# A change to a kernel

A Trainium2 kernel in raw Bass. Each change is traced through the code before it is run; then its result is given, and at the end why.

## The inputs

From the reference program:

~~~python
D_MODEL = 1024
BATCH = 1
SEQ = 1024
DEPTH = 1
N_MEM = 256
D_FF = 2816
D_POOL = 512
POOL_WINDOWS = (2, 4, 8, 16)
N_POOL_GROUPS = len(POOL_WINDOWS)
POOL_GROUP = D_POOL // N_POOL_GROUPS
D_SSM = 256
SSM_GROUP = 16
N_SSM_GROUPS = D_SSM // SSM_GROUP
SSM_STATE = 64
N_XHEADS = 4
XHEAD_DIM = D_MODEL // N_XHEADS
D_IN = D_POOL + D_SSM + 2 * D_MODEL
EPS = 1e-6
kernel_name = "hybrid_pool_s5_gated_encoder_layer"
~~~

The reference program's inputs, by name, type and shape:

~~~text
x: float32 [1, 1024, 1024]
mem: float32 [1, 256, 1024]
ffn1_norm: float32 [1, 1024]
ffn1_w_gate: float32 [1, 1024, 2816]
ffn1_w_up: float32 [1, 1024, 2816]
ffn1_w_down: float32 [1, 2816, 1024]
mix_norm: float32 [1, 1024]
w_in: float32 [1, 1024, 2816]
pool_w: float32 [1, 4, 128, 128]
pool_scale: float32 [1, 512]
w_pool_proj: float32 [1, 512, 1024]
ssm_a_re: float32 [1, 2, 16, 64]
ssm_a_im: float32 [1, 2, 16, 64]
ssm_log_dt: float32 [1, 2, 16]
ssm_b_re: float32 [1, 2, 16, 64, 16]
ssm_b_im: float32 [1, 2, 16, 64, 16]
ssm_c_re: float32 [1, 2, 16, 16, 64]
ssm_c_im: float32 [1, 2, 16, 16, 64]
ssm_d: float32 [1, 256]
w_glu_val: float32 [1, 256, 1024]
w_glu_gate: float32 [1, 256, 1024]
w_mix_out: float32 [1, 1024, 1024]
xattn_norm: float32 [1, 1024]
mem_norm: float32 [1, 1024]
w_q: float32 [1, 1024, 1024]
w_kv: float32 [1, 1024, 2048]
w_xo: float32 [1, 1024, 1024]
ffn2_norm: float32 [1, 1024]
ffn2_w_gate: float32 [1, 1024, 2816]
ffn2_w_up: float32 [1, 1024, 2816]
ffn2_w_down: float32 [1, 2816, 1024]
final_norm: float32 [1024]
~~~

## The kernel

This version passes the check below. Parts that the changes do not touch are left out, as marked.

~~~python
import numpy as np
import concourse.bass as bass
from concourse import mybir
from contextlib import ExitStack
F32 = mybir.dt.float32
F32R = mybir.dt.float32r
ALU = mybir.AluOpType
ACT = mybir.ActivationFunctionType
AX = mybir.AxisListType.X
P = 128
D = 1024
L = 1024
KT = D // P
HALF = 512
F_FF = 2816
FT = F_FF // P
N_MEM = 256
HEADS = 4
HD = D // HEADS
# ... lines 20 to 22 left out
HG = 16
# ... lines 24 to 26 left out
PAIRS = G // 2
# ... lines 28 to 30 left out
RING = 6
KV_BUFFER = (0, 1, 2, 3, 0, 1, 2, 3, 0, 1, 2, 4, 0, 1, 2, 4)
KP, FP, MP = KT // 2, FT // 2, KT // 2
# ... lines 34 to 46 left out
GU_N = 7 * FT
# ... lines 48 to 53 left out
DN = (((0,), 0, (((0, 1), 1), ((1, 1), 1)), 2),
# ... lines 55 to 62 left out
DN_N = len(DN) * FP
DN_STEPS, DN_BANKS, DN_EVACS = len(DN) * (FP - 1), len(DN) * MP, DN_TARGETS[-1] * MP
LAST_STEPS, LAST_SUMS, LAST_SPREAD, LAST_ROOT = 4, 1, 3, 73
LAST_ODD, LAST_ODD_ADDS = (58, 59, 60, 62), (63, 64, 66)
# ... lines 67 to 73 stand in the diff
        for i in range(7):
            if f == 0:
                uses += [("turn", TURN_AT.index((n, i)))] if (n, i) in TURN_AT else []
                uses += [("kern", KERN_AT.index((n, i)))] if (n, i) in KERN_AT else []
            else:
                uses += [("sums",)] if (n, i) == SUMS_AT else [("spread", 0), ("spread", 1)] if (n, i) == SPREAD_AT else []
# ... lines 80 to 86 left out
        self.sem, self.n = sem, 0
    def add(self, k=1):
# ... lines 89 to 94 left out
        self.kind, self.key, self.halves, self.raw = kind, key, halves, raw
        self.landed, self.load_after, self.after, self.part = [], 0, [], 0
# ... lines 97 to 108 left out
def weight_plan():
    ops, holder = [], [None] * RING
# ... lines 111 to 118 left out
        op.after = [holder[h].release for h in op.halves if holder[h]]
# ... lines 120 to 126 left out
        after = sorted({x for r in raw for x in last_read[r] if x})
        for r in raw:
            landed[r] += 16 * loads
        return after, [(r, landed[r]) for r in raw]
# ... lines 131 to 180 left out
    return ops
def build(nc, a):
    ctx = ExitStack()
    with ctx:
        def sem(name):
            return ctx.enter_context(nc.semaphore(name))
        def tensors(where, specs):
# ... lines 188 to 196 stand in the diff
                                                     ("nidx", [P, NC], F32), ("turn8", [P, COLS], F32)])
        pscale, m8, dskip, edge, eye = tensors(ctx, [
            ("pscale", [P, 4], F32), ("m8", [P, COLS], F32), ("dskip", [2 * HG, PAIRS], F32),
            ("edge", [P, 4, 2, PAD], F32), ("eye", [2 * HG, HG], F32)])
        stat, norm, mem_rows = tensors(ctx, [("stat", [P, 2, 4, 4], F32), ("norm", [P, 4, L // P], F32),
                                             ("mem_rows", [P, N_MEM // P], F32)])
        with ExitStack() as v:
            mem_t, mem_sq, mem_g, start_room, mem_n = tensors(v, [
                ("mem_t", [P, KT, N_MEM], F32), ("mem_sq", [P, KT, N_MEM], F32), ("mem_g", [P, KT, N_MEM], F32),
                ("start_room", [P, 3 * KT * N_MEM], F32), ("mem_n", [P, KT, N_MEM], F32)])
        with ExitStack() as v:
            xb_hi, xb_lo, f_g, raw2 = tensors(v, [
# ... lines 209 to 252 left out
        ps = [ctx.enter_context(nc.psum_tensor(f"ps{i}", [P, 2, HALF], F32)) for i in range(4)]
# ... lines 254 to 260 left out
        d_act = scratch("d_act", (len(DN), FP, P, HALF))
# ... lines 262 to 278 left out
        s_msq, s_total, s_fac, s_fsp, s_mg, s_mn, s_xn = (sem(n) for n in
# ... lines 280 to 290 left out
        s_yst, s_yld = [sem("y_stored0"), sem("y_stored1")], sem("y_loaded")
        s_k_in, s_v_in = [sem("k_loaded0"), sem("k_loaded1")], [sem("v_loaded0"), sem("v_loaded1")]
        s_final, s_out = sem("out_half_final"), sem("out_stored")
# ... lines 294 to 300 stand in the diff
             "b_lo_written", "squared", "squares_added"))
        s_diag, s_spread, s_rn = sem("diag_written"), sem("norm_spread"), sem("norm_kept")
        s_gcopy, s_gadd, s_gate, s_silu, s_act, s_actst, s_act_g, s_gstore = (sem(n) for n in
# ... lines 304 to 309 left out
        sums = ps[3]
# ... lines 311 to 354 left out
        def ffn_bank(f, *use):
            r = BANK_AT[f][use] % 8
            pair = (finished["pairs", f] + 2 * f + r // 2) % 4
            return ps[pair if f else FIRST_PAIRS[pair]][:, r % 2]
# ... lines 359 to 403 left out
        def v_out(t):
            return xt_hi[:, 2 * t:2 * t + 2, KP - 2], xt_lo[:, 2 * t:2 * t + 2, KP - 2]
        def kv_home(u):
            return (raw[:, 0], raw[:, 1], acc[:], start_room[:, KV_ROOM:KV_ROOM + D], sq[:])[KV_BUFFER[u]]
        def key_bank(j):
            return (ps[3][:, 0], ps[3][:, 1], ps[2][:, 0], ps[2][:, 1])[j]
        def last_bank(c, k):
            return ffn_bank(1, "dn", 5, 2 * (1 - c) + k)
# ... lines 412 to 417 stand in the diff
            if j == 2 * HEADS - 2:
                return [k[:].rearrange("p a b n -> p a (b n)") for k in (k_hi, k_lo)]
            return pt_hi[:], pt_lo[:]
        @block.tensor
        def _(pe):
# ... lines 423 to 426 left out
            def mm(out, lhsT, rhs, start, stop, done=False, signal=None):
# ... lines 428 to 431 left out
                elif signal:
                    ins.then_inc(signal, 1)
# ... lines 434 to 452 left out
            def wait_dve():
                pe.wait_ge(s_d2p, ready.add())
# ... lines 455 to 487 left out
            def spread(width):
# ... lines 489 to 495 left out
            def ffn(f):
# ... lines 497 to 530 left out
                def gu_pass(op, bank, kp):
# ... lines 532 to 535 left out
                    last = kp == KP - 1
# ... lines 537 to 539 left out
                def wait_b_low(kp):
                    pe.wait_ge(s_xb_lo, 2 * (KP * f + kp + 1))
                def wait_t_low(kp):
                    pe.wait_ge(s_xt_lo, 2 * (KP * f + kp + 1))
# ... lines 544 to 549 left out
                if combined_first(f, 0):
# ... lines 551 to 558 left out
                    for kp in range(KP):
                        pe.wait_ge(s_xb_lo, 2 * KP * 2 + kp + 1)
# ... lines 561 to 572 left out
                for n in range(1, FT):
                    for i, name in enumerate(GU_ORDER):
# ... lines 575 to 579 left out
                        if f == 1 and (n, i) == SUMS_AT:
                            wait_bank("sums")
                            pe.wait_ge(s_sqadd, KT - 1)
                            for c in range(L // P):
                                ins = nc.tensor.matmul(ffn_bank(f, "sums")[:, c:c + 1], acc[:, c * P:(c + 1) * P],
                                                       ones[:, 0:1], start=True, stop=True)
# ... lines 586 to 591 stand in the diff
                                mm(ffn_bank(f, "spread", c), ones_r[:], diag_hi[:, at], True, False)
                                mm(ffn_bank(f, "spread", c), ones_r[:], diag_lo[:, at], False, True,
                                   signal=s_spread if c else None)
                        wait_bank("gu", n, i)
                        wait_low(op)
                        for kp in range(KP):
                            gu_pass(op, ffn_bank(f, "gu", n, i), kp)
                def dn_pass(op, d, mp):
# ... lines 600 to 606 left out
                    mm(bank, w_lo[:, h, mp], ahi, False, end,
                       signal=s_dbank if end else s_dstep if mp == MP - 1 else None)
                apart = DN_N - LAST_STEPS if f else DN_N
                for d in range(apart):
# ... lines 611 to 613 left out
                    for mp in range(MP):
                        if d % FP == 0:
                            wait_bank("dn", d // FP, mp)
                        dn_pass(op, d, mp)
                if f:
                    ops = [next(passes) for _ in range(LAST_STEPS)]
# ... lines 620 to 629 left out
            def last_sums(c):
# ... lines 631 to 636 left out
                if c == 0:
                    pe.wait_ge(s_bsq, KT + 3 * MP)
                    pe.wait_ge(s_fac, 3)
# ... lines 640 to 643 left out
            def last_spread(c):
                pe.wait_ge(s_fac, 4 - c)
# ... lines 646 to 653 left out
                nc.tensor.matmul(last_bank(c, 1), ones_r[:], diag_lo[:, 0:HALF], start=False, stop=True).then_inc(s_fsp, 1)
# ... lines 655 to 890 left out
            assert next(passes, None) is None
        @block.sync
        def _(sp):
# ... lines 894 to 901 stand in the diff
            def act_load(f, s, c):
                k0, k1 = ACT_CHUNKS[c]
                t, k = act_home(s, k0)
                arrived, _ = acts_arrived(f, s, k0)
                sp.dma_start(t[:, k:k + k1 - k0], d_act[DN[s][3], k0:k1].rearrange("k p x -> p k x")).then_inc(arrived, 16)
            def before_down(f, d):
                if d == 0:
                    act_store(f, FP - 2)
                for s, first, emptied in ((2, 6, None), (3, 16, None), (4, 26, 0), (5, 40, 2), (6, 51, 3)):
                    if d == first and emptied is None:
                        sp.wait_ge(s_gstep, GU_N * (f + 1))
                    elif d == first:
                        sp.wait_ge(s_a_lo, DN_N * f + FP * (emptied + 1))
                    if first <= d < first + 2 * len(ACT_CHUNKS) and (d - first) % 2 == 0:
                        act_load(f, s, (d - first) // 2)
            def room(op):
                for by, count in op.load_after:
                    sp.wait_ge(s_w_low[by], count)
            def load_kv(u):
                b = KV_BUFFER[u]
                before = [p for p in range(u) if KV_BUFFER[p] == b]
                if before:
                    sp.wait_ge(s_kvused, before[-1] + 1)
                elif b == 4:
                    sp.wait_ge(s_fsp, 2)
                sp.dma_start(kv_home(u), a["kv"][u]).then_inc(s_kvraw[b], 16)
            def load_x(m):
                sp.dma_start(h[:, m], a["x"][m]).then_inc(s_x[m], 16)
            def store_values():
                sp.wait_ge(s_vlo, 2)
                for d, t in ((d_kv_hi, xt_hi), (d_kv_lo, xt_lo)):
                    sp.dma_start(d[1].rearrange("p (j c) -> p j c", j=4), t[:, :, KP - 2].bitcast(F32)).then_inc(s_vstore, 16)
            def store_keys(j):
                sp.wait_ge(s_klo, j + 1)
# ... lines 936 to 938 left out
            sp.dma_start(gains[:], a["gains"]).then_inc(s_gains, 16)
            sp.dma_start(mem_t[:], a["mem"]).then_inc(s_mem, 16)
            load_kv(0)
            load_x(0)
            sp.dma_start(start_room[:, 0:n_prep], a["prep"]).then_inc(s_pl, 16)
# ... lines 944 to 950 left out
            for op in plan:
                if op.kind == "unit":
                    room(op)
                    sp.dma_start(raw_half(op.raw[0]), a["weights"][op.key]).then_inc(raw_landed[op.raw[0]], 16)
                elif op.kind == "gu":
# ... lines 956 to 958 left out
                    if n == 1:
                        if f == 0:
# ... lines 961 to 967 left out
                            sp.wait_ge(s_kvused, 2 * KT - 2)
                        else:
                            sp.wait_ge(s_prod, finished["w_xo"])
# ... lines 971 to 974 left out
                    if f == 0 and n == FT - 1:
                        sp.wait_ge(s_tabst, 64)
                        sp.wait_ge(s_fstore, 32)
                        sp.wait_ge(s_kstore, 32)
                        for m in range(KT):
                            sp.dma_start(h[:, m], a["x"][m]).then_inc(s_xre, 16)
# ... lines 981 to 984 left out
                else:
# ... lines 986 to 988 left out
                    for k, b in enumerate(DN[s][0][:2]):
                        sp.dma_start(raw_part(op, k), a[f"dn{f + 1}"][b, kp]).then_inc(raw_landed[op.landed[0][0]], 16)
            second = [m for m in range(KT) if m not in POOL_SECOND]
            for k, m in enumerate(second):
                sp.wait_ge(s_final, k + 1)
                sp.dma_start(a["out"][m, :, HALF:L], h[:, m, HALF:L]).then_inc(s_out, 16)
            for k, m in enumerate(POOL_SECOND):
                sp.wait_ge(s_pfinal, k + 1)
                sp.dma_start(a["out"][m, :, HALF:L], h[:, m, HALF:L]).then_inc(s_out, 16)
            for k, m in enumerate(m for m in range(KT) if m not in POOL_FIRST):
                sp.wait_ge(s_final, len(second) + k + 1)
                sp.dma_start(a["out"][m, :, 0:HALF], h[:, m, 0:HALF]).then_inc(s_out, 16)
            sp.wait_ge(s_out, 16 * 2 * KT)
        @block.gpsimd
        def _(pool):
# ... lines 1004 to 1007 left out
            def low(op, src):
# ... lines 1009 to 1011 left out
                add(lo, src, hi.bitcast(F32), op=ALU.subtract).then_inc(s_w_low["pool"], 1)
            def unit(op):
# ... lines 1014 to 1023 left out
                nc.gpsimd.tensor_scalar(hi, src, 1.0, 0.0, ALU.mult, ALU.add).then_inc(s_w_hi, 1)
                pool.wait_ge(s_w_hi, op.high)
                add(lo, src, hi.bitcast(F32), op=ALU.subtract).then_inc(s_w_low["pool"], 1)
            def product(ops):
                by = {op.key[3]: op for op in ops}
                b = [raw_block(ops[0], k) for k in range(4)]
# ... lines 1030 to 1032 left out
                def lower(name):
                    low(by[name], b[block_of(by[name])])
                late = ops[0].key[:2] == (1, 1)
# ... lines 1036 to 1041 stand in the diff
                if combined_first(*ops[0].key[:2]):
                    lower("s1")
                    pool.wait_ge(s_w_low["pool"], by["s1"].low[1])
                    total(b[2], b[2], b[0])
                    lower("s2")
                    pool.wait_ge(s_w_low["pool"], by["s2"].low[1])
                    pool.wait_ge(s_w_sum, n_sum + 1)
                    total(b[2], b[2], b[3], ALU.subtract)
                    lower("s3")
                    lower("w22")
                    pool.wait_ge(s_w_low["pool"], by["w22"].low[1])
                    pool.wait_ge(s_w_sum, n_sum + 2)
                    total(b[3], b[3], b[1])
                    pool.wait_ge(s_w_sum, n_sum + 3)
                    total(b[2], b[2], b[3])
# ... lines 1057 to 1070 stand in the diff
                    pool.wait_ge(s_w_sum, n_sum + 1)
                    total(b[2], b[0], b[3], ALU.subtract)
                    pool.wait_ge(s_w_low["pool"], by["w12"].low[1])
                    total(b[1], b[1], b[0])
                    lower("w22")
                    lower("s3")
                    lower("s4")
            def down(ops):
                def total(op):
                    w = DN[op.key[1]][0]
                    if len(w) > 1:
                        landed(op)
                        add(raw_part(op, 0), raw_part(op, 0), raw_part(op, 1),
                            op=ALU.add if w[2] > 0 else ALU.subtract).then_inc(s_w_sum, 1)
# ... lines 1085 to 1093 left out
            def tt(out, x, y, op=ALU.mult, tally=small):
                link(add(out, x, y, op=op), tally)
            def ts(out, x, s1, s2=0.0, op0=ALU.mult, op1=ALU.add, tally=small):
                link(nc.gpsimd.tensor_scalar(out, x, s1, s2, op0, op1), tally)
# ... lines 1098 to 1155 left out
            for c, tiles in ((1, POOL_SECOND), (0, POOL_FIRST)):
                pool.wait_ge(s_rows, 2 - c)
                at = slice(c * HALF, (c + 1) * HALF)
                for m in tiles:
                    add(h[:, m, at], h[:, m, at], pool_factors(c), op=ALU.mult).then_inc(s_pfinal, 1)
        @block.scalar
        def _(act):
            from_dve, to_dve = Tally(s_d2a), Tally(s_a2d)
            def wait_dve():
                act.wait_ge(s_d2a, from_dve.add())
# ... lines 1166 to 1181 left out
            def root(n=L // P):
                one(norm[:, 1, 0:n], norm[:, 0, 0:n], ACT.Sqrt)
# ... lines 1184 to 1197 left out
            nc.scalar.activation(m8[:], PL["dtar"], ACT.Exp, scale=float(T))
            nc.scalar.activation(k_mag, k_mag, ACT.Exp)
            nc.scalar.activation(PL["s"], PL["rr"], ACT.Sin)
# ... lines 1201 to 1211 stand in the diff
                else:
                    for r, count in op.landed:
                        act.wait_ge(raw_landed[r], count)
                for name, count in op.after:
                    act.wait_ge(released[name], count)
                src = raw_block(op, block_of(op)) if op.kind == "gu" else raw_part(op, 0)
                nc.scalar.activation(w_hi[:, op.halves[0]].rearrange("p k c -> p (k c)"), src, ACT.Copy).then_inc(s_w_high, 1)
            def ffn(f, gi, weights_at, beside=lambda n, i: None, next_hi=None):
                ops = ffn_ops[f]
                gain = lambda m: gains[:, gi, m:m + 1]
                two = lambda t: t.rearrange("p (c x) -> p c x", c=2)
# ... lines 1223 to 1228 left out
                def opening_raw():
                    for k in range(KP):
                        for j in range(2):
# ... lines 1232 to 1235 left out
                            nc.scalar.activation(X[j][:], h[:, m], ACT.Copy, scale=gain(m)).then_inc(s_xf, 1)
                            splits(("tile", m))
                        for j in range(2):
                            act.wait_ge(s_xd, 4 * (KP * f + k) + 2 * j + 2)
                            nc.scalar.activation(xt_hi[:, 2 * j:2 * j + 2, k], two(X[j]), ACT.Copy).then_inc(s_xt_hi, 1)
                        splits(("kp", k))
                        if k < KP - 1:
                            act.wait_ge(s_xt_lo, 2 * (KP * f + k + 1))
                            square(2 * k, sq if k else acc)
                            square(2 * k + 1, rn)
                            splits(("squares", k))
# ... lines 1247 to 1256 stand in the diff
                def block(k, b):
                    m, at = 2 * k + (b > 0), slice(HALF, L) if b == 2 else slice(0, HALF)
                    nc.scalar.activation(xb_hi[:, b, k], h[:, m, at], ACT.Copy, scale=gain(m)).then_inc(s_xb_hi, 1)
                def keys_high(j):
                    act.wait_ge(s_kvused, KT + 2 * j + 2)
                    nc.scalar.activation(k_out(j)[0], key_bank(j), ACT.Copy).then_inc(s_khi, 1)
                def values_high(t):
                    act.wait_ge(s_kvused, KT)
                    act.wait_ge(s_total, 2)
                    nc.scalar.activation(v_out(t)[0], ps[t][:], ACT.Copy, scale=mem_rows[:, t:t + 1]).then_inc(s_vhi, 1)
                def b_high(k):
                    act.wait_ge(s_xn, 2 * k + 2)
                    nc.scalar.activation(xb_hi[:, 0, k], h[:, 2 * k, 0:HALF], ACT.Copy).then_inc(s_xb_hi, 1)
                    nc.scalar.activation(xb_hi[:, 1:3, k], two(h[:, 2 * k + 1]), ACT.Copy).then_inc(s_xb_hi, 1)
                def t_high(k):
                    for j in range(2):
                        act.wait_ge(s_xd, 4 * k + 2 * j + 2)
                        nc.scalar.activation(xt_hi[:, 2 * j:2 * j + 2, k], two(h[:, 2 * k + j]), ACT.Copy).then_inc(s_xt_hi, 1)
                def opening_normalised():
                    act.wait_ge(s_fsp, 2)
                    act.wait_ge(s_pd, 3)
                    nc.scalar.activation(rn[:, 0:N_KEPT], start_room[:, KEPT_AT:KEPT_AT + N_KEPT], ACT.Copy).then_inc(s_kept, 1)
# ... lines 1279 to 1296 left out
                    act.wait_ge(s_xt_lo, 2 * KP)
# ... lines 1298 to 1300 left out
                else:
                    opening_raw()
                def copy(dst, n, i):
# ... lines 1304 to 1318 stand in the diff
                            copy(F[0][:, C1], 0, 1)
                        if combined_first(f, n) and i == 4:
# ... lines 1321 to 1334 stand in the diff
                            silu(n // 2, 1 - i)
# ... lines 1336 to 1342 stand in the diff
                for d in range(DN_N):
                    if d + 4 < DN_N:
                        act_high(f, d + 4)
                    if GU_N + d + 6 < len(ops):
                        block_high(ops[GU_N + d + 6])
# ... lines 1348 to 1360 left out
                else:
                    for c, tiles in ((1, POOL_SECOND), (0, POOL_FIRST)):
                        for m in tiles:
                            at = slice(c * HALF, (c + 1) * HALF)
                            nc.scalar.activation(h[:, m, at], h[:, m, at], ACT.Copy, scale=gains[:, 5, m:m + 1]).then_inc(s_scaled, 1)
# ... lines 1366 to 1375 left out
            def factor_rows(c):
                act.wait_ge(s_fsp, 3 if c else 5)
                nc.scalar.activation(pool_factors(c), last_bank(1, c), ACT.Copy).then_inc(s_rows, 1)
            def first_acts(f, i):
                last = GU_N * f + 7 * (FT - 1)
                for at, s, c in ((1, 0, 0), (1, 0, 1), (1, 0, 2), (1, 0, 3), (2, 0, 4), (2, 1, 0), (2, 1, 1),
                                 (7, 1, 2), (7, 1, 3), (7, 1, 4)):
                    if at == i:
                        act.wait_ge(s_gstep, last + i)
                        act.wait_ge(s_gstore, 32 * (FP - 1) * (f + 1))
# ... lines 1386 to 1391 left out
            def finish_half(d):
                if d in LAST_ODD:
                    q = LAST_ODD.index(d)
                    act.wait_ge(s_bgo, KT + q + 1)
                    if q == 0:
                        act.wait_ge(s_a_lo, DN_N + FP * 4)
                    if q == 3:
                        act.wait_ge(s_badd, KT - 2 + 1)
                    nc.scalar.activation((acc[:], rn[:], f_g[:, 0], rn[:])[q], h[:, 2 * q + 1], ACT.Square).then_inc(s_bsq, 1)
# ... lines 1401 to 1588 left out
            def softmax(j):
                wait_dve()
                pair = finished_product("scores", j)
                for t in range(4):
                    run(prob[:, j % 2, t], pair[:, t // 2, (t % 2) * N_MEM:(t % 2 + 1) * N_MEM], ACT.Exp,
                        last=(t == 3), bias=stat[:, j % 2, 1, t:t + 1], scale=HD ** -0.5, accum_out=stat[:, j % 2, 2, t:t + 1])
# ... lines 1595 to 1622 left out
        def _(dve):
            step, prod, free = Tally(s_dve), Tally(s_prod), Tally(s_free)
            to_act, from_act, to_pe = Tally(s_d2a), Tally(s_a2d), Tally(s_d2p)
# ... lines 1626 to 1644 left out
            def tt(out, x, y, op=ALU.mult, tally=step):
                link(v.tensor_tensor(out, x, y, op), tally)
            def ts(out, x, s1, s2=None, op0=ALU.mult, op1=None, tally=step):
                if op1 is None:
                    link(v.tensor_scalar(out, x, s1, None, op0), tally)
                else:
                    link(v.tensor_scalar(out, x, s1, s2, op0, op1), tally)
            def stt(out, x, s, y, op0, op1, tally=step):
                link(v.scalar_tensor_tensor(out=out, in0=x, scalar=s, in1=y, op0=op0, op1=op1), tally)
            def cp(out, x, tally=step):
                link(v.tensor_copy(out, x), tally)
# ... lines 1656 to 1661 left out
            def cosine(c):
                tt(c, c, c)
                ts(c, c, -2.0, 1.0, ALU.mult, ALU.add)
            def mean_square(sums, n, tally=to_act):
                dve.wait_ge(s_norm, norms.add())
                ts(norm[:, 0, 0:n], sums[:, 0:n], 1.0 / D, EPS, ALU.mult, ALU.add, tally=tally)
            def factor_columns(n, signal=None, tally=step):
                x, root, y, z = (norm[:, k, 0:n] for k in range(4))
# ... lines 1670 to 1682 stand in the diff
                y, z = factor_columns(n)
                cp(norm_hi[:, 0:n], y)
                tt(z, y, norm_hi[:, 0:n].bitcast(F32), ALU.subtract)
                eye_n = ident[:].unsqueeze(1).to_broadcast([P, n, P])
                tt(diag_hi[:, 0:w].rearrange("p (c t) -> p c t", c=n), eye_n,
                   norm_hi[:, 0:n].bitcast(F32).unsqueeze(2).to_broadcast([P, n, P]))
                ins = v.tensor_tensor(diag_lo[:, 0:w].rearrange("p (c t) -> p c t", c=n), eye_n,
                                      z.unsqueeze(2).to_broadcast([P, n, P]), ALU.mult)
                if signal:
                    ins.then_inc(signal, 1)
                else:
                    link(ins, to_pe)
# ... lines 1695 to 1705 left out
            v.memset(rn[:, 0:HALF], 0.0).then_inc(s_zeros, 1)
            dve.wait_ge(s_gains, 16)
            dve.wait_ge(s_mem, 16)
            for k in range(KT):
                v.tensor_scalar(mem_g[:, k], mem_t[:, k], gains[:, 3, k:k + 1], None, ALU.mult).then_inc(s_mg, 1)
# ... lines 1711 to 1727 left out
                add_x(m)
            n = L // P
            mean_square(sums[:, 1], n)
# ... lines 1731 to 1741 stand in the diff
                tt(re, re, tmp, ALU.subtract)
            def complex_mult_im(im, ar, ai, br, bi, tmp, tally=step, neg=False):
                tt(im, ar, bi)
                tt(tmp, ai, br)
                if neg:
                    stt(im, im, -1.0, tmp, ALU.mult, ALU.subtract, tally=tally)
# ... lines 1748 to 1863 left out
            def opening(spare, evacuate):
                cp(spare, wait_product(), tally=free)
# ... lines 1866 to 1870 left out
            def ffn(f, gi, new=None, behind=lambda n: None, next_lo=None):
                adds = Tally(s_gadd)
                adds.n = gadds_before(f, 0)
                C0, C1 = slice(0, HALF), slice(HALF, L)
                two = lambda t: t.rearrange("p (c x) -> p c x", c=2)
                def tile(m):
# ... lines 1877 to 1887 stand in the diff
                    v.scalar_tensor_tensor(out=y[:, C1], in0=x[:, C0], scalar=-1.0, in1=y[:, C1],
                                           op0=ALU.mult, op1=ALU.subtract).then_inc(s_xd, 1)
                    dve.wait_ge(s_xd, count + 3)
                    v.scalar_tensor_tensor(out=y[:, C0], in0=y[:, C1], scalar=-1.0, in1=y[:, C0],
                                           op0=ALU.mult, op1=ALU.subtract).then_inc(s_xd, 1)
                def x_sums_low(k, x, y):
                    for j, src in enumerate((x, y)):
                        dve.wait_ge(s_xt_hi, 2 * (KP * f + k) + j + 1)
                        v.tensor_tensor(xt_lo[:, 2 * j:2 * j + 2, k], two(src), xt_hi[:, 2 * j:2 * j + 2, k].bitcast(F32),
                                        ALU.subtract).then_inc(s_xt_lo, 1)
                def add_squares(m):
                    dve.wait_ge(s_sq, KT * f + m + 1)
                    if m:
                        v.tensor_tensor(acc[:], acc[:], (sq, rn)[m % 2][:], ALU.add).then_inc(s_sqadd, 1)
                        dve.wait_ge(s_sqadd, m)
                def x_low(k, b):
                    m, at = 2 * k + (b > 0), C1 if b == 2 else C0
                    dve.wait_ge(s_xb_hi, 2 * KP * f + (2 * KP + k if b == 2 else 2 * k + b) + 1)
                    v.scalar_tensor_tensor(out=xb_lo[:, b, k], in0=h[:, m, at], scalar=gains[:, gi, m:m + 1],
                                           in1=xb_hi[:, b, k].bitcast(F32), op0=ALU.mult, op1=ALU.subtract).then_inc(s_xb_lo, 1)
                def b_low(k):
                    for j in range(2):
# ... lines 1910 to 1915 left out
                        v.tensor_tensor(out, x, hi.bitcast(F32), ALU.subtract).then_inc(s_xb_lo, 1)
                def keys_low(j):
                    dve.wait_ge(s_khi, j + 1)
                    hi, lo = k_out(j)
                    v.tensor_tensor(lo, key_bank(j), hi.bitcast(F32), ALU.subtract).then_inc(s_klo, 1)
                def values_low(t):
                    dve.wait_ge(s_vhi, t + 1)
                    hi, lo = v_out(t)
                    v.scalar_tensor_tensor(out=lo, in0=ps[t][:], scalar=mem_rows[:, t:t + 1], in1=hi.bitcast(F32),
                                           op0=ALU.mult, op1=ALU.subtract).then_inc(s_vlo, 1)
# ... lines 1926 to 1931 stand in the diff
                        if k < KP - 1:
                            add_squares(2 * k)
                            add_squares(2 * k + 1)
                    for k in range(KP):
                        x_low(k, 0)
                        x_low(k, 1)
                    for k in range(KP):
                        x_low(k, 2)
                def opening_normalised():
                    xs = lambda k: (h[:, 2 * k], h[:, 2 * k + 1])
                    dve.wait_ge(s_fsp, 2)
                    factor = ps[2][:].rearrange("p c n -> p (c n)")
                    for m in range(KT):
                        v.scalar_tensor_tensor(out=h[:, m], in0=h[:, m], scalar=gains[:, gi, m:m + 1], in1=factor,
                                               op0=ALU.mult, op1=ALU.mult).then_inc(s_xn, 1)
# ... lines 1947 to 1972 left out
                def op_done(n, i):
                    dve.wait_ge(s_gstep, GU_N * f + 7 * n + i + 1)
                def copied(n, k):
                    dve.wait_ge(s_gcopy, gcopies_before(f, n) + k)
                if combined_first(f, 0):
                    F = [f_g[:, 0], f_g[:, 1]]
# ... lines 1979 to 1987 left out
                    op_done(0, 6)
                    copied(0, 2)
                    add(F[0][:, C1], q["w11"], F[0][:, C1])
                    add(F[1][:, C0], q["w11"], F[1][:, C0])
                    add(F[1][:, C1], q["w11"], F[1][:, C1])
# ... lines 1993 to 2004 stand in the diff
                        ins = v.tensor_tensor(F[t], F[t], factor, ALU.mult)
                    if n % 2:
# ... lines 2007 to 2009 left out
                def halves(q, F):
                    add(F[1][:, C0], q["s3"], F[0][:, C1])
                    add(F[1][:, C1], q["s1"], F[1][:, C0])
# ... lines 2013 to 2019 stand in the diff
                    copied(n, 1)
# ... lines 2021 to 2040 stand in the diff
                    if not (f and n == 1):
                        op_done(n, 5)
                        halves(q, F)
                    scale(n, 1)
                    if last:
                        act_low(f, 2)
                    op_done(n, 6)
                    add(F[0][:, C1], q["s4"], F[0][:, C1])
                    assert adds.n == gadds(f, n)
                    scale(n, 0)
                    if last:
# ... lines 2052 to 2058 stand in the diff
                for d in range(4, DN_N):
                    act_low(f, d)
# ... lines 2061 to 2067 stand in the diff
                        if s == 5:
                            dve.wait_ge(s_dev, dn_evacs(f, 3) + (k - 2) * len(DN[4][2]))
                            first(finals)
# ... lines 2071 to 2108 left out
            def scale_last(m, c):
# ... lines 2110 to 2112 left out
                v.scalar_tensor_tensor(out=h[:, m, at], in0=h[:, m, at], scalar=gains[:, 5, m:m + 1], in1=last_bank(c, 1),
                                       op0=ALU.mult, op1=ALU.mult).then_inc(s_final, 1)
            def finish_half(d):
                if d in LAST_ODD_ADDS:
                    q = LAST_ODD_ADDS.index(d) + 1
                    dve.wait_ge(s_bsq, KT + q + 1)
                    tt(acc[:], acc[:], (rn[:], f_g[:, 0], rn[:])[q - 1], ALU.add, tally=last_adds)
                if d in (69, 70):
                    for mp in (0, 1) if d == 69 else (2, 3):
                        evacuate(1, 5, mp)
                        dve.wait_ge(s_dev, dn_evacs(1, 4) + (mp + 1) * len(DN[5][2]))
                        first(finals)
# ... lines 2125 to 2141 stand in the diff
                    v.tensor_tensor(y[:, C0], y[:, C0], x[:, C0], ALU.subtract).then_inc(s_act, 1)
            def act_low(f, d):
                dve.wait_ge(s_a_hi, DN_N * f + d + 1)
                v.tensor_tensor(xt_lo[:, 3, d % 4], acts_at(d // FP, d % FP), xt_hi[:, 3, d % 4].bitcast(F32),
                                ALU.subtract).then_inc(s_a_lo, 1)
            def w_low(f, d):
                op = dn_op(f, d)
                if op.low[0] == "dve":
# ... lines 2150 to 2152 left out
                    v.tensor_tensor(lo, raw_part(op, 0), hi.bitcast(F32), ALU.subtract).then_inc(s_w_low["dve"], 1)
            def evacuate(f, s, mp):
# ... lines 2155 to 2157 left out
                for (i, c), sign in DN[s][2]:
                    x = h[:, 2 * mp + i, c * HALF:(c + 1) * HALF]
                    v.scalar_tensor_tensor(out=x, in0=bank, scalar=0.5 * sign, in1=x, op0=ALU.mult, op1=ALU.add).then_inc(s_dev, 1)
# ... lines 2161 to 2166 left out
            def add_next(f, q):
# ... lines 2168 to 2170 left out
                elif q:
                    v.tensor_tensor(acc[:], acc[:], (rn, sq)[q % 2][:], ALU.add).then_inc(s_badd, 1)
# ... lines 2173 to 2189 left out
            s_out(1, wait_product(), rn[:], free)
# ... lines 2191 to 2410 left out
def kernel(**inputs):
# ... lines 2412 to 2427 left out
    cp = [f[k][0].transpose(0, 1, 3, 2).reshape(2, PAIRS, P, HG) for k in ("ssm_c_re", "ssm_c_im")]
# ... lines 2429 to 2435 left out
    arrays["ones"], arrays["ident"] = np.ones((P, P), np.float32), np.eye(P, dtype=np.float32)
    arrays["eye"] = np.tile(np.eye(HG, dtype=np.float32), (2, 1))
    edge = np.empty((4, 2, PAD), np.float32)
    for g, w in enumerate(WINDOWS):
        for side, t in enumerate((np.arange(PAD), np.arange(L - PAD, L))):
# ... lines 2441 to 2447 stand in the diff
    r = run_bass_kernel_spmd(nc, [{f"in_{n}": x for n, x in arrays.items()}], core_ids=[0])
    return r.results[0]["out"].reshape(D, L).T.reshape(1, L, D)
~~~

## The check

Each version is built for the chip and then run in the instruction-level simulator with its race detector on. The run must end, and the outputs must be finite and agree with the reference within bounds. A version can fail by a data race, a semaphore race, a deadlock, NaN or inf, wrong values, a read of memory that it has not written, or a refusal by the build. The simulator fills memory that was never written with NaN and refuses most reads of bytes that still belong to an earlier tile.

## Change 1, to the kernel above

~~~diff
--- before.py
+++ after.py
@@ -67,7 +67,7 @@
 LAST_EVEN, LAST_EVEN_ADDS = (67, 68), (71, 72)
 POOL_SECOND, POOL_FIRST = (4, 5, 6, 7), (5, 7)
 ODD_FIRST = (1, 3, 5, 7, 0, 2, 4, 6)
-SUMS_AT, SPREAD_AT = (1, 3), (1, 6)
+SUMS_AT, SPREAD_AT = (1, 2), (2, 0)
 def bank_ring(f):
     uses = []
     for n in range(FT):
@@ -188,9 +188,10 @@
             return [where.enter_context(nc.sbuf_tensor(n, s, d)) for n, s, d in specs]
         w_hi, w_lo, raw = tensors(ctx, [("w_hi", [P, RING, KP, P], F32R), ("w_lo", [P, RING, KP, P], F32R),
                                         ("raw", [P, 2, D], F32)])
-        acc = tensors(ctx, [("acc", [P, L], F32)])[0]
         with ExitStack() as v:
             diag_hi, diag_lo = tensors(v, [("diag_hi", [P, L], F32R), ("diag_lo", [P, L], F32R)])
+        f_g2 = tensors(ctx, [("f_g2", [P, 2, L], F32)])[0]
+        acc = tensors(ctx, [("acc", [P, L], F32)])[0]
         sq, rn = tensors(ctx, [("sq", [P, L], F32), ("rn", [P, L], F32)])
         gains, ones, ident = tensors(ctx, [("gains", [P, 6, KT], F32), ("ones", [P, P], F32), ("ident", [P, P], F32)])
         ones_r, norm_hi, nidx, turn8 = tensors(ctx, [("ones_r", [P, P], F32R), ("norm_hi", [P, L // P], F32R),
@@ -294,7 +295,7 @@
         s_scaled, s_rows, s_pfinal = sem("gain_applied"), sem("factors_copied"), sem("out_half_final_by_pool")
         s_beside = sem("unit_hi_written_by_act")
         s_zeros = sem("zeros_written")
-        s_xdiag = sem("x_diag_hi_written")
+        s_xdiag, s_nhi = sem("x_diag_hi_written"), sem("norm_hi_written")
         s_prob, s_mixed = sem("probabilities_normalised"), sem("mixed_hi_written")
         s_tile, s_xf, s_xd, s_xt_hi, s_xt_lo, s_xb_hi, s_xb_lo, s_sq, s_sqadd = (sem(n) for n in
             ("x_tile_final", "x_scaled", "x_blocks_summed", "t_hi_written", "t_lo_written", "b_hi_written",
@@ -412,6 +413,11 @@
         def last_squares(q, c):
             a, b = slice(0, HALF), slice(HALF, L)
             return (f_g[:, 0, a], f_g[:, 0, b], rn[:, b], (rn[:, a], sq[:, b])[1 - c])[q]
+        def even_home(p):
+            return f_g2 if p % 2 else f_g
+        def gate_up_home(n):
+            even = even_home(n // 2)
+            return (acc[:], sq[:]) if n % 2 else (even[:, 0], even[:, 1])
         def pool_factors(c):
             return acc[:, HALF:L] if c else f_g[:, 0, 0:HALF]
         def pt(j):
@@ -586,6 +592,7 @@
                             ins.then_inc(s_norm, 1)
                         if f == 1 and (n, i) == SPREAD_AT:
                             pe.wait_ge(s_diag, 1)
+                            pe.wait_ge(s_xdiag, 2)
                             for c in range(2):
                                 at = slice(c * HALF, (c + 1) * HALF)
                                 wait_bank("spread", c)
@@ -894,8 +901,8 @@
             def act_store(f, p):
                 two = lambda t: t.rearrange("p (c x) -> p c x", c=2)
                 sp.wait_ge(s_act_g, (FP - 1) * f + p + 1)
-                sp.dma_start(d_act[1:4:2, p].rearrange("c p x -> p c x"), two(f_g[:, 0])).then_inc(s_gstore, 16)
-                sp.dma_start(d_act[6, p], f_g[:, 1, 0:HALF]).then_inc(s_gstore, 16)
+                sp.dma_start(d_act[1:4:2, p].rearrange("c p x -> p c x"), two(even_home(p)[:, 0])).then_inc(s_gstore, 16)
+                sp.dma_start(d_act[6, p], even_home(p)[:, 1, 0:HALF]).then_inc(s_gstore, 16)
                 sp.wait_ge(s_act, FP * f + p + 1)
                 for x, to in ((two(acc[:]), d_act[0:3:2, p]), (two(sq[:]), d_act[4:6, p])):
                     sp.dma_start(to.rearrange("c p x -> p c x"), x).then_inc(s_actst, 16)
@@ -1036,6 +1043,8 @@
                 if late:
                     landed(ops[0])
                     lower("w11")
+                    pool.wait_ge(s_xb_lo, 2 * KP * 2 + KP)
+                    lower("w12")
                 landed(ops[0], 1)
                 total(b[2], b[2], b[3])
                 landed(ops[0], 0)
@@ -1057,14 +1066,14 @@
                     lower("w11")
                     lower("w12")
                     lower("s4")
-                    pool.wait_ge(s_xb_lo, 2 * KP * 2 + KP)
                 else:
                     if not late:
                         lower("w11")
                     pool.wait_ge(s_w_low["pool"], by["w11"].low[1])
                     pool.wait_ge(s_w_sum, n_sum)
                     total(b[0], b[0], b[2])
-                    lower("w12")
+                    if not late:
+                        lower("w12")
                     lower("s2")
                     lower("s1")
                     pool.wait_ge(s_w_low["pool"], by["s1"].low[1])
@@ -1201,11 +1210,14 @@
             nc.scalar.activation(PL["c"], PL["rr"], ACT.Sin, scale=0.5).then_inc(s_pa, 1)
             nc.scalar.activation(k_s, k_ang, ACT.Sin)
             nc.scalar.activation(k_c, k_ang, ACT.Sin, scale=0.5).then_inc(s_pa, 1)
-            root()
-            wait_dve()
-            for c in range(L // P):
-                ins = nc.scalar.activation(diag_hi[:, c * P:(c + 1) * P], ident[:], ACT.Copy, scale=norm[:, 2, c:c + 1])
-            ins.then_inc(s_xdiag, 1)
+            def factor_high():
+                root()
+                wait_dve()
+                nc.scalar.activation(norm_hi[:], norm[:, 2], ACT.Copy).then_inc(s_nhi, 1)
+                for c in range(L // P):
+                    ins = nc.scalar.activation(diag_hi[:, c * P:(c + 1) * P], ident[:], ACT.Copy, scale=norm[:, 2, c:c + 1])
+                ins.then_inc(s_xdiag, 1)
+            factor_high()
             def block_high(op):
                 if op.sum:
                     act.wait_ge(s_w_sum, op.sum)
@@ -1247,10 +1259,11 @@
                     for k in range(KP):
                         block(k, 0)
                         block(k, 1)
-                        if k == 2:
-                            block_high(ops[6])
+                        if k >= 2:
+                            block_high(ops[4 + k])
                     for k in range(KP):
                         block(k, 2)
+                    block_high(ops[8])
                     act.wait_ge(s_xt_lo, 2 * KP * (f + 1))
                     square(KT - 2, sq)
                     square(KT - 1, rn)
@@ -1304,15 +1317,16 @@
                     act.wait_ge(s_gstep, GU_N * f + 7 * n + i + 1)
                     nc.scalar.activation(dst, ffn_bank(f, "gu", n, i), ACT.Copy).then_inc(s_gcopy, 1)
                 def silu(p, t):
+                    even = even_home(p)
                     if f == 0:
                         act.wait_ge(s_gadd, gadds(f, 2 * p))
-                        nc.scalar.activation(f_g[:, t], f_g[:, t], ACT.Silu, scale=-1.0 if t else 1.0).then_inc(s_silu, 1)
+                        nc.scalar.activation(even[:, t], even[:, t], ACT.Silu, scale=-1.0 if t else 1.0).then_inc(s_silu, 1)
                     else:
                         act.wait_ge(s_gate, 2 * p + (1 if t else 2))
-                        nc.scalar.activation(f_g[:, t], f_g[:, t], ACT.Silu).then_inc(s_silu, 1)
+                        nc.scalar.activation(even[:, t], even[:, t], ACT.Silu).then_inc(s_silu, 1)
                 C0, C1 = slice(0, HALF), slice(HALF, L)
                 for n in range(FT):
-                    F = [(f_g[:, 0], f_g[:, 1]), (acc[:], sq[:])][n % 2]
+                    F = gate_up_home(n)
                     for i in range(7):
                         j = 7 * n + i
                         if combined_first(f, n) and i == 3:
@@ -1321,14 +1335,20 @@
                             copy(F[0][:, C0], 0, 4)
                         if not combined_first(f, n) and i == (0 if n % 2 else 3):
                             if f and n == 1:
-                                root()
+                                factor_high()
                                 act.wait_ge(s_norm, 5)
                             elif n == 1:
                                 act.wait_ge(s_lastst, 32)
-                            elif n:
-                                act.wait_ge(s_actst if n % 2 else s_gstore, 32 * ((FP - 1) * f + n // 2))
+                            elif n % 2:
+                                act.wait_ge(s_actst, 32 * ((FP - 1) * f + n // 2))
+                            elif n > 2:
+                                act.wait_ge(s_gstore, 32 * ((FP - 1) * f + n // 2 - 1))
                             copy(F[0][:, C0], n, 0)
                         if f == 1 and n == 1 and i == 6:
+                            act.wait_ge(s_spread, 1)
+                            for c in range(2):
+                                ins = nc.scalar.activation(rn[:, c * HALF:(c + 1) * HALF], ffn_bank(f, "spread", c), ACT.Copy)
+                            ins.then_inc(s_rn, 1)
                             silu(0, 1)
                             silu(0, 0)
                         if n % 2 and (n > 1 or f == 0) and i < 2:
@@ -1336,7 +1356,7 @@
                         beside(n, i)
                         if n == FT - 1:
                             first_acts(f, i)
-                        if f == 0 or j:
+                        if f == 0 or j > 2:
                             block_high(ops[j + 6])
                         if n == FT - 1 and i >= 3:
                             act_high(f, i - 3)
@@ -1670,13 +1690,19 @@
                 wait_act()
                 link(v.reciprocal(y, root))
                 tt(z, y, y)
-                tt(z, z, x)
-                ts(z, z, -0.5, 1.5, ALU.mult, ALU.add)
+                stt(z, z, -0.5, x, ALU.mult, ALU.mult)
                 if signal:
-                    v.tensor_tensor(y, y, z, ALU.mult).then_inc(signal, 1)
+                    v.scalar_tensor_tensor(out=y, in0=z, scalar=1.5, in1=y, op0=ALU.add, op1=ALU.mult).then_inc(signal, 1)
                 else:
-                    tt(y, y, z, tally=tally)
+                    stt(y, z, 1.5, y, ALU.add, ALU.mult, tally=tally)
                 return y, z
+            def factor_low(k, signal):
+                n = L // P
+                y, z = factor_columns(n, tally=to_act)
+                dve.wait_ge(s_nhi, k)
+                tt(z, y, norm_hi[:].bitcast(F32), ALU.subtract)
+                v.tensor_tensor(diag_lo[:].rearrange("p (c t) -> p c t", c=n), ident[:].unsqueeze(1).to_broadcast([P, n, P]),
+                                z.unsqueeze(2).to_broadcast([P, n, P]), ALU.mult).then_inc(signal, 1)
             def factor_diag(sums, w, signal=None):
                 n = w // P
                 mean_square(sums, n)
@@ -1731,11 +1757,7 @@
             dve.wait_ge(s_fsp, 1)
             v.tensor_tensor(mem_n[:], mem_g[:], sums[:, 0, 0:N_MEM].unsqueeze(1).to_broadcast([P, KT, N_MEM]), ALU.mult
                             ).then_inc(s_mn, 1)
-            y, z = factor_columns(n, tally=to_act)
-            cp(norm_hi[:, 0:n], y)
-            tt(z, y, norm_hi[:, 0:n].bitcast(F32), ALU.subtract)
-            v.tensor_tensor(diag_lo[:].rearrange("p (c t) -> p c t", c=n), ident[:].unsqueeze(1).to_broadcast([P, n, P]),
-                            z.unsqueeze(2).to_broadcast([P, n, P]), ALU.mult).then_inc(s_fac, 1)
+            factor_low(1, s_fac)
             def complex_mult_re(re, ar, ai, br, bi, tmp):
                 tt(re, ar, br)
                 tt(tmp, ai, bi)
@@ -1877,11 +1899,16 @@
                     if new:
                         new(m)
                     first(tiles)
+                def x_difference(k, x):
+                    if f:
+                        dve.wait_ge(s_xf, 2 * k + 1)
+                    v.tensor_tensor(x[:, C0], x[:, C0], x[:, C1], ALU.subtract).then_inc(s_xd, 1)
                 def x_sums(k, x, y):
                     if f:
                         dve.wait_ge(s_xf, 2 * k + 2)
+                    else:
+                        x_difference(k, x)
                     count = 4 * (KP * f + k)
-                    v.tensor_tensor(x[:, C0], x[:, C0], x[:, C1], ALU.subtract).then_inc(s_xd, 1)
                     dve.wait_ge(s_xd, count + 1)
                     v.tensor_tensor(x[:, C1], y[:, C1], x[:, C1], ALU.subtract).then_inc(s_xd, 1)
                     dve.wait_ge(s_xd, count + 2)
@@ -1926,6 +1953,7 @@
                 def opening_raw():
                     for k in range(KP):
                         tile(2 * k)
+                        x_difference(k, sq[:])
                         tile(2 * k + 1)
                         x_sums(k, sq[:], rn[:])
                         x_sums_low(k, sq[:], rn[:])
@@ -1993,12 +2021,13 @@
                     add(F[0][:, C1], q["s4"], F[0][:, C1])
                     add(F[0][:, C0], q["w12"], F[0][:, C0])
                     assert adds.n == gadds(f, 0)
-                    factor_diag(ffn_bank(f, "sums"), L, s_diag)
+                    mean_square(ffn_bank(f, "sums"), L // P)
+                    factor_low(2, s_diag)
                 def scale(n, t):
-                    F = [(f_g[:, 0], f_g[:, 1]), (acc[:], sq[:])][n % 2]
+                    F = gate_up_home(n)
                     if f == 0 and n % 2 == 0:
                         return
-                    factor = f_g[:, t] if n % 2 else rn[:]
+                    factor = even_home(n // 2)[:, t] if n % 2 else rn[:]
                     if t:
                         ins = v.scalar_tensor_tensor(out=F[t], in0=F[t], scalar=-1.0, in1=factor, op0=ALU.mult, op1=ALU.mult)
                     else:
@@ -2013,7 +2042,7 @@
                     add(F[1][:, C0], q["w22"], F[1][:, C0])
                     add(F[0][:, C1], q["s1"], F[0][:, C1])
                 for n in range(f, FT):
-                    F = [(f_g[:, 0], f_g[:, 1]), (acc[:], sq[:])][n % 2]
+                    F = gate_up_home(n)
                     q = {name: ffn_bank(f, "gu", n, i) for i, name in enumerate(GU_ORDER)}
                     last = n == FT - 1
                     op_done(n, 2)
@@ -2021,20 +2050,17 @@
                     add(F[0][:, C1], q["s2"], F[0][:, C0])
                     add(F[0][:, C0], q["w12"], F[0][:, C0])
                     if f and n == 1:
-                        dve.wait_ge(s_spread, 1)
-                        for c in range(2):
-                            ins = v.tensor_copy(rn[:, c * HALF:(c + 1) * HALF], ffn_bank(f, "spread", c))
-                        ins.then_inc(s_rn, 1)
+                        op_done(n, 5)
+                        halves(q, F)
                         dve.wait_ge(s_rn, 1)
                         scale(0, 1)
                         scale(0, 0)
-                        op_done(n, 5)
-                        halves(q, F)
                     if n % 2:
                         for t in (1, 0):
                             dve.wait_ge(s_silu, 2 * (FP * f + n // 2) + 2 - t)
                             if f:
-                                tt(f_g[:, t], f_g[:, t], rn[:])
+                                even = even_home(n // 2)
+                                tt(even[:, t], even[:, t], rn[:])
                     if last:
                         act_low(f, 0)
                         act_low(f, 1)
@@ -2052,7 +2078,7 @@
                         act_low(f, 3)
                     if n % 2 and not last:
                         for k in range(5):
-                            act_sum(k)
+                            act_sum(k, n // 2)
                     behind(n)
                 if f == 0:
                     dve.wait_ge(s_xre, 16 * KT)
@@ -2061,7 +2087,7 @@
                     if d + 2 < DN_N:
                         w_low(f, d + 2)
                     if d < 9:
-                        act_sum(d - 4, last=True)
+                        act_sum(d - 4, FP - 1, last=True)
                     s, k = d // FP, d % FP
                     if s and 3 <= k < 3 + MP and not (f == 1 and s == 6):
                         evacuate(f, s - 1, k - 3)
@@ -2125,17 +2151,17 @@
                 if d in LAST_EVEN_ADDS:
                     for q in (0, 1) if d == LAST_EVEN_ADDS[0] else (2, 3):
                         add_last(q, 1)
-            def act_sum(k, last=False):
-                x, y = acc, sq
+            def act_sum(k, p, last=False):
+                x, y, even = acc, sq, even_home(p)
                 C0, C1 = slice(0, HALF), slice(HALF, L)
                 if k == 0:
-                    tt(f_g[:, 0, C0], x[:, C0], x[:, C1], ALU.add)
+                    tt(even[:, 0, C0], x[:, C0], x[:, C1], ALU.add)
                 if k == 1:
-                    tt(f_g[:, 0, C1], x[:, C0], y[:, C1], ALU.add)
+                    tt(even[:, 0, C1], x[:, C0], y[:, C1], ALU.add)
                 if k == 2 and last:
                     tt(acts_at(len(DN) - 1, FP - 1), y[:, C0], y[:, C1], ALU.add)
                 elif k == 2:
-                    v.tensor_tensor(f_g[:, 1, C0], y[:, C0], y[:, C1], ALU.add).then_inc(s_act_g, 1)
+                    v.tensor_tensor(even[:, 1, C0], y[:, C0], y[:, C1], ALU.add).then_inc(s_act_g, 1)
                 if k == 3:
                     tt(x[:, C1], x[:, C1], y[:, C1], ALU.subtract)
                 if k == 4:
@@ -2441,7 +2467,8 @@
             count = np.minimum(t + w - w // 2, L) - np.maximum(t - w // 2, 0)
             edge[g, side] = w / count
     arrays["edge"] = A(np.broadcast_to(edge, (P, 4, 2, PAD)))
-    nc = bacc.Bacc("TRN2", target_bir_lowering=False, num_devices=1)
+    nc = bacc.Bacc("TRN2", target_bir_lowering=False, num_devices=1,
+                    dynamic_dma_scratch_size=8192)
     aps = {n: nc.dram_tensor(f"in_{n}", x.shape, F32, kind="ExternalInput").ap() for n, x in arrays.items()}
     aps["out"] = nc.dram_tensor("out", (KT, P, L), F32, kind="ExternalOutput").ap()
     build(nc, aps)
~~~

### Trace

1. Hunks in order.
- `SUMS_AT`, `SPREAD_AT` move from (1,3),(1,6) to (1,2),(2,0), which shifts bank ring positions of FFN 1.
- `f_g2` [P,2,L] F32 is added over the bytes of `diag_hi`/`diag_lo`; `acc` follows it, and `sq`, `rn` no longer share bytes with diag.
- New semaphore `s_nhi`.
- `even_home(p)` picks `f_g` or `f_g2`; `gate_up_home(n)` follows it.
- PE also waits `s_xdiag` 2 before spread.
- `act_store` reads `even_home(p)`.
- Pool: the `s_xb_lo` 20 wait moves into product (1,1), and `w12` is lowered earlier there.
- ACT: `factor_high` writes `norm_hi` and `diag_hi`, twice in all; `block_high` of ops 7 and 8 moves into the opening; silu uses `even_home`; the `s_gstore` wait is one pair looser; ACT copies spread into `rn`; per-step highs start at j > 2.
- DVE: fused factor arithmetic, `factor_low`, an earlier `x_difference`, halves of n=1 before scale(0), and `act_sum(k, p)`.
- DMA scratch is set to 8192.

2. Space. `f_g2` takes 2·1024·4 = 8192 bytes per partition. Before, diag (2·4096) shared bytes with `sq` and `rn`; now it shares with `f_g2`. Growth is 8192 bytes. The Trainium skill's SBUF page puts the descriptor scratch at 16 KiB per partition; 16384 − 8192 = 8192 is freed. The balance is zero. Closed.

3. Does diag collide with `f_g2`? The first x spread ends at `s_fsp` 2, which `opening_normalised` waits for before n=2 on ACT. In FFN 1, ACT at (1,6) runs `act.wait_ge(s_spread, 1)` before its n=2 copy into `f_g2`. After each FFN, the last odd pair is 9; `first_acts` waits `s_gstore` for 32·10·(f+1), the full total, before the act highs that DVE's down phase waits on, so later diag writes follow that store. Pair 10 is even and lives in `f_g`. Closed.

4. Factor handshake. DVE `mean_square` gives one `to_act` and `y` gives one; ACT `root()` and `wait_dve()` take two. In FFN 1 DVE formerly gave one and ACT took one; both sides grow by one. ACT writes `norm_hi` after `y`, and `dve.wait_ge(s_nhi, k)` with k=1, then 2, precedes the subtraction. PE waits for `s_diag` 1 and `s_xdiag` 2, covering both diag tiles. Algebra: z = −0.5·y²·x, then (z+1.5)·y, equal to the old form. Operands are SBUF F32. Closed.

5. Can FFN 1 lock up at n=1? Taking one ring position per printed use, gu(0,*) holds 0–6, (1,0)=7, (1,1)=8, sums=9, (1,2)…(1,6)=10…14, spread=15,16, (2,0)=17. Sums takes bank 1 after (0,1), which ACT copies in n=0. ACT stalls in `factor_high` at (1,0) having issued highs up to ops[12]; sums needs only ops 7 and 8 before it. Spread takes banks of (1,0) and (1,1), drained by ACT's copy and DVE's first adds. ACT at (1,6) waits for spread having issued highs through ops[18], while PE needs ops[13]. DVE runs the halves before waiting for `s_rn`. The exact `wait_bank` bodies are left out. No cycle appears in the printed lines.

6. Early highs. Ops[6], [7] and [8] are covered by k=2, k=3 and after block 2; j=3 resumes at ops[9]. None is skipped or duplicated. Ops[7] and [8] reuse ring slots of about ops 1 and 2; the (1,0) pool order starts s1, s2, s3, which use t blocks written before these highs. Pool order of lows stays w11, w12, s2, s1, so counts keep their meaning; `total(b[1], b[1], b[0])` still waits for w12's low. The `landed` body is left out. Nothing fails here.

7. `rn` and `sq` in n=1. ACT's `rn` write follows `s_spread`, PE's sums waited `s_sqadd` KT−1, so the squares in `rn` were consumed. `sq` is no longer diag, so halves before spread damage nothing. `x_difference` waits `s_xf` 2k+1, which is the first scaled tile of k. Its increment remains the first of four. Closed.

8. Reuse of the even buffers. The writer of pair p is ACT's copy at n=2p. The reader of pair p−2 is:
`sp.dma_start(d_act[1:4:2, p]..., two(even_home(p)[:, 0])).then_inc(s_gstore, 16)` and a second DMA with another 16.
The new wait is `elif n > 2: act.wait_ge(s_gstore, 32 * ((FP - 1) * f + n // 2 - 1))`. For f=0: n=4 waits 32, n=6 waits 64, n=20 waits 288. Before, n=2 waited 32, n=4 waited 64.
The total is the right total for stores through p−2. Can other increments meet it?

9. At n=4, f=0, stores of pair 0 give 32 and stores of pair 1 give 32 more to the same semaphore. Pair 1's stores are released by `sp.wait_ge(s_act_g, 2)`, raised by `act_sum(2, 1)` at the end of DVE's n=3. That needs silu of pair 1, issued by ACT early in n=3. It needs nothing from ACT at n=4. So both pairs' stores can be in flight when ACT tests ≥ 32, and one DMA of pair 0 plus one of pair 1 reaches 32 while the other DMA of pair 0 still reads `f_g`.
In the old code pair 1's store could not start before this wait, since its data is produced by ACT after it; the count was unambiguous.

10. Does another wait order pair 0's completion before pair 1's stores? Between the two stores SP waits for `s_act`, an engine semaphore, and weight `room` counts from lows. ACT at n=3 waits `s_actst` 32, but that semaphore belongs to the other two DMAs of pair 0, issued later on the queue. The skill's DMA page says completion is not FIFO per issuing engine and that two DMAs in flight on one semaphore let an earlier threshold pass too soon; it asks for one semaphore per in-flight slot. No printed wait closes it. The placement of the `act_store` calls is left out, but `act_store` itself has no wait on `s_gstore`.

11. The same applies at n=6, 8, … 20 and in FFN 1 (n=4 waits 352 with 384 reachable). `s_actst` stays sound: its wait at n=3 precedes the values that pair 1's acc/sq stores need.

12. Weighing. Space, aliasing, factor handshake and bank order close on printed lines. The fault met first is the `s_gstore` wait at n=4 of FFN 0: a threshold that increments of two pairs' stores can meet, with the buffer overwrite behind it as a consequence. The forecast is a semaphore race; what could save it is only a checker treating one queue's DMAs as completing in order, or a hidden SP wait.

Verdict before the run: it fails with a semaphore race (chance of passing: 24 in 100).

### Result

The version passed the check. It also gave the right result on a Trainium2 chip.

## Why change 1 passed

A near version read memory that it had not written, or went out of bounds:

~~~text
RuntimeError: Attempt to read data for sbuf tensor diag_hi (id: 11) accessed memory that's potentially conflicting with
  - sq (line 188, 
~~~

From that version to this one:

~~~diff
--- before.py
+++ after.py
@@ -189,8 +189,8 @@
         w_hi, w_lo, raw = tensors(ctx, [("w_hi", [P, RING, KP, P], F32R), ("w_lo", [P, RING, KP, P], F32R),
                                         ("raw", [P, 2, D], F32)])
+        with ExitStack() as v:
+            diag_hi, diag_lo = tensors(v, [("diag_hi", [P, L], F32R), ("diag_lo", [P, L], F32R)])
         f_g2 = tensors(ctx, [("f_g2", [P, 2, L], F32)])[0]
         acc = tensors(ctx, [("acc", [P, L], F32)])[0]
-        with ExitStack() as v:
-            diag_hi, diag_lo = tensors(v, [("diag_hi", [P, L], F32R), ("diag_lo", [P, L], F32R)])
         sq, rn = tensors(ctx, [("sq", [P, L], F32), ("rn", [P, L], F32)])
         gains, ones, ident = tensors(ctx, [("gains", [P, 6, KT], F32), ("ones", [P, P], F32), ("ident", [P, P], F32)])
~~~

The riskiest place is the second factor in FFN 1. `factor_high` and `factor_low` fill `diag_hi` and `diag_lo`, and PE reads them only at the new `SPREAD_AT` (2, 0). Meanwhile DVE runs `halves(q, F)` for n=1 before `dve.wait_ge(s_rn, 1)`. There F is `(acc[:], sq[:])`, so it writes `sq` with no wait for the spread.

The near version declared the diag pair after `acc`, over the bytes of `sq` and `rn`. Its message names a read of `diag_hi` conflicting with `sq`. The writer is likely `halves`, since the message does not name the instruction.

This version declares the pair before `f_g2`. Each side is 8192 bytes per partition, so diag lies over `f_g2` only. `f_g2` is the home of pair 1, whose first FFN 1 write is ACT's copy at n=2. ACT reaches it after `act.wait_ge(s_spread, 1)` at (1, 6), when the PE reads are done.

In the kernel before the change, diag also shared bytes with `sq`, but DVE waited for `s_spread` and `s_rn` before `halves`. The deciding rule comes from the code and the message: bytes shared by two tensors may be rewritten only after the last read.

The trace in hindsight. Steps 9 and 10 went wrong. Step 9 is right that pair 1's stores need nothing from ACT at n=4, but wrong to conclude that one DMA of pair 0 and one of pair 1 can make up the 32. Step 10 dismisses the `s_actst` wait because that semaphore counts other DMAs.

Pair 1's stores need `act_sum`, which reads the `acc` and `sq` values of n=3. DVE builds those on ACT's copy into `acc`, which ACT issues only after its `act.wait_ge(s_actst, ...)` for 32 has passed. The `s_actst` DMAs of pair 0 follow its `s_gstore` DMAs on the same queue, and all of them have 128 partitions outermost, so they use 16 engines. The DMA page says each increment lands only after every earlier write from its engine. The `s_actst` total therefore implies that pair 0's `s_gstore` writes landed before pair 1's are issued. Step 10 cited the page's non-FIFO warning, whose example is a k = 1 DMA after a k = 16 one, and left out this rule.

Step 11 saw the n=3 wait protect the `acc`/`sq` stores but not the others. Its claim that the same race recurs at the later even n and in FFN 1 is false for the same reason, and so is the forecast in step 12. Steps 3 and 7 closed the aliasing correctly.

To carry over. When a shared DMA semaphore's wait is loosened by one buffer, trace which earlier wait gates the next buffer's DMAs, and apply the strongly ordered increment rule with the engine count k. When a read of overlaid scratch is moved later, check every write to the tensor it lies over.
